# A change to a kernel

A Trainium2 kernel in Tile. Each change is traced through the code before it is run; then its result is given, and at the end why.

## The reference

~~~python
import jax, jax.numpy as jnp
from jax import lax
import numpy as np
D_MODEL = 1024
BATCH = 1
SEQ = 1024
DEPTH = 1
MIX_WIDTH = D_MODEL
SB_WIDTH = MIX_WIDTH // 2
SB_HEAD_DIM = 64
SB_HEADS = SB_WIDTH // SB_HEAD_DIM
HG_WIDTH = MIX_WIDTH - SB_WIDTH
HG_HEAD_DIM = 128
HG_HEADS = HG_WIDTH // HG_HEAD_DIM
D_FF = 2816
Q_BLOCK = 128
HG_CHUNK = 64
EPS = 1e-6
IN_WIDTHS = (SB_WIDTH, SB_WIDTH, SB_WIDTH, HG_WIDTH, HG_WIDTH, HG_WIDTH, HG_WIDTH)
IN_COLS = sum(IN_WIDTHS)
IN_SPLITS = tuple(int(s) for s in np.cumsum(IN_WIDTHS)[:-1])
kernel_name = "hybrid_stickbreak_hgrn2_macaron"
def rmsnorm(x, gain):
    xf = x.astype(jnp.float32)
    y = xf * lax.rsqrt(jnp.mean(xf * xf, axis=-1, keepdims=True) + EPS)
    return (y * gain.astype(jnp.float32)).astype(x.dtype)
def head_rmsnorm(o, gain, n_heads, head_dim):
    B, T, _ = o.shape
    of = o.astype(jnp.float32).reshape(B, T, n_heads, head_dim)
    of = of * lax.rsqrt(jnp.mean(of * of, axis=-1, keepdims=True) + EPS)
    return of.reshape(B, T, n_heads * head_dim) * gain.astype(jnp.float32)
def swiglu(h, w_gate, w_up, w_down):
    return (jax.nn.silu(h @ w_gate) * (h @ w_up)) @ w_down
def split_heads(a, n_heads, head_dim):
    B, T, _ = a.shape
    return a.reshape(B, T, n_heads, head_dim).transpose(0, 2, 1, 3)
def merge_heads(a):
    B, H, T, Dh = a.shape
    return a.transpose(0, 2, 1, 3).reshape(B, T, H * Dh)
def stick_breaking_attention(q, k, v):
    B, H, T, Dh = q.shape
    n_blocks = T // Q_BLOCK
    scale = Dh ** -0.5
    q_blocks = q.reshape(B, H, n_blocks, Q_BLOCK, Dh).transpose(2, 0, 1, 3, 4)
    key_pos = jnp.arange(T)
    def block(args):
        q_blk, blk_idx = args
        z = jnp.einsum('bhqd,bhkd->bhqk', q_blk, k) * scale
        q_pos = blk_idx * Q_BLOCK + jnp.arange(Q_BLOCK)
        causal = key_pos[None, :] < q_pos[:, None]
        log_beta = jax.nn.log_sigmoid(z)
        log_rest = jnp.where(causal, jax.nn.log_sigmoid(-z), 0.0)
        tail = lax.cumsum(log_rest, axis=3, reverse=True) - log_rest
        w = jnp.where(causal, jnp.exp(log_beta + tail), 0.0)
        return jnp.einsum('bhqk,bhkd->bhqd', w, v)
    out = lax.map(block, (q_blocks, jnp.arange(n_blocks)))
    return out.transpose(1, 2, 0, 3, 4).reshape(B, H, T, Dh)
def hgrn2_chunkwise(q, k, v, log_f):
    B, H, T, Dk = q.shape
    Dv = v.shape[-1]
    n = T // HG_CHUNK
    def to_chunks(a):
        return a.reshape(B, H, n, HG_CHUNK, a.shape[-1]).transpose(2, 0, 1, 3, 4)
    qc, kc, vc = to_chunks(q), to_chunks(k), to_chunks(v)
    bc = lax.cumsum(to_chunks(log_f), axis=3)
    idx = jnp.arange(HG_CHUNK)
    incl = (idx[:, None] >= idx[None, :])[:, :, None]
    def step(S, xs):
        q_c, k_c, v_c, b_c = xs
        diff = b_c[:, :, :, None, :] - b_c[:, :, None, :, :]
        decay = jnp.where(incl, jnp.exp(jnp.minimum(diff, 0.0)), 0.0)
        scores = jnp.einsum('bhtd,bhsd,bhtsd->bhts', q_c, k_c, decay)
        o_intra = jnp.einsum('bhts,bhsv->bhtv', scores, v_c)
        o_inter = jnp.einsum('bhtd,bhdv->bhtv', q_c * jnp.exp(b_c), S)
        b_last = b_c[:, :, -1:, :]
        S_new = jnp.exp(b_last[:, :, 0, :])[..., None] * S + jnp.einsum(
            'bhsd,bhsv->bhdv', k_c * jnp.exp(b_last - b_c), v_c)
        return S_new, o_intra + o_inter
    S0 = jnp.zeros((B, H, Dk, Dv), jnp.float32)
    _, o = lax.scan(step, S0, (qc, kc, vc, bc))
    return o.transpose(1, 2, 0, 3, 4).reshape(B, H, T, Dv)
def setup_inputs(seed: int = 0) -> dict:
    key = jax.random.key(seed)
    ks = jax.random.split(key, 20)
    f32 = jnp.float32
    def normal(k, shape, scale):
        return jax.random.normal(k, shape, f32) * scale
    def gain(k, shape):
        return 1.0 + 0.02 * jax.random.normal(k, shape, f32)
    return {
        "x": jax.random.normal(ks[0], (BATCH, SEQ, D_MODEL), f32),
        "ffn1_norm": gain(ks[1], (DEPTH, D_MODEL)),
        "ffn1_w_gate": normal(ks[2], (DEPTH, D_MODEL, D_FF), D_MODEL ** -0.5),
        "ffn1_w_up": normal(ks[3], (DEPTH, D_MODEL, D_FF), D_MODEL ** -0.5),
        "ffn1_w_down": normal(ks[4], (DEPTH, D_FF, D_MODEL), D_FF ** -0.5),
        "mix_norm": gain(ks[5], (DEPTH, D_MODEL)),
        "w_in": normal(ks[6], (DEPTH, D_MODEL, IN_COLS), D_MODEL ** -0.5),
        "sb_out_norm": gain(ks[7], (DEPTH, SB_WIDTH)),
        "hg_lower_bound_logits": normal(ks[8], (DEPTH + 1, HG_WIDTH), 0.1),
        "hg_out_norm": gain(ks[9], (DEPTH, HG_WIDTH)),
        "w_out": normal(ks[10], (DEPTH, MIX_WIDTH, D_MODEL), MIX_WIDTH ** -0.5),
        "ffn2_norm": gain(ks[11], (DEPTH, D_MODEL)),
        "ffn2_w_gate": normal(ks[12], (DEPTH, D_MODEL, D_FF), D_MODEL ** -0.5),
        "ffn2_w_up": normal(ks[13], (DEPTH, D_MODEL, D_FF), D_MODEL ** -0.5),
        "ffn2_w_down": normal(ks[14], (DEPTH, D_FF, D_MODEL), D_FF ** -0.5),
        "final_norm": gain(ks[15], (D_MODEL,)),
    }
def reference(x, ffn1_norm, ffn1_w_gate, ffn1_w_up, ffn1_w_down, mix_norm, w_in, sb_out_norm,
              hg_lower_bound_logits, hg_out_norm, w_out, ffn2_norm, ffn2_w_gate, ffn2_w_up,
              ffn2_w_down, final_norm):
    f32 = jnp.float32
    lower_bounds = lax.cumsum(jax.nn.softmax(hg_lower_bound_logits.astype(f32), axis=0), axis=0)
    for l in range(DEPTH):
        h = rmsnorm(x, ffn1_norm[l])
        x = x + 0.5 * swiglu(h, ffn1_w_gate[l], ffn1_w_up[l], ffn1_w_down[l])
        h = rmsnorm(x, mix_norm[l])
        proj = h @ w_in[l]
        q_sb, k_sb, v_sb, q_hg, f_hg, i_hg, g_hg = jnp.split(proj, IN_SPLITS, axis=-1)
        o_sb = stick_breaking_attention(split_heads(q_sb.astype(f32), SB_HEADS, SB_HEAD_DIM),
                                        split_heads(k_sb.astype(f32), SB_HEADS, SB_HEAD_DIM),
                                        split_heads(v_sb.astype(f32), SB_HEADS, SB_HEAD_DIM))
        o_sb = head_rmsnorm(merge_heads(o_sb), sb_out_norm[l], SB_HEADS, SB_HEAD_DIM)
        lb = lower_bounds[l]
        forget = lb + (1.0 - lb) * jax.nn.sigmoid(f_hg.astype(f32))
        q_h = jax.nn.silu(q_hg.astype(f32))
        o_hg = hgrn2_chunkwise(split_heads(q_h, HG_HEADS, HG_HEAD_DIM),
                               split_heads(1.0 - forget, HG_HEADS, HG_HEAD_DIM),
                               split_heads(i_hg.astype(f32), HG_HEADS, HG_HEAD_DIM),
                               split_heads(jnp.log(forget), HG_HEADS, HG_HEAD_DIM))
        o_hg = head_rmsnorm(merge_heads(o_hg), hg_out_norm[l], HG_HEADS, HG_HEAD_DIM) * jax.nn.silu(g_hg.astype(f32))
        mixed = jnp.concatenate([o_sb, o_hg], axis=-1).astype(x.dtype)
        x = x + mixed @ w_out[l]
        h = rmsnorm(x, ffn2_norm[l])
        x = x + 0.5 * swiglu(h, ffn2_w_gate[l], ffn2_w_up[l], ffn2_w_down[l])
    return rmsnorm(x, final_norm)
_drawn_inputs = setup_inputs
def setup_inputs(seed=0):
    import zlib
    import numpy as np
    out = dict(_drawn_inputs(seed))
    spreads = {}
    factors = {'ffn1_norm': 5.615,
     'mix_norm': 3.328,
     'sb_out_norm': 5.211,
     'hg_lower_bound_logits': 8.0,
     'hg_out_norm': 8.0,
     'ffn2_norm': 8.0,
     'final_norm': 2.863}
    for name, (base, spread) in spreads.items():
        noise = np.random.default_rng([zlib.crc32(name.encode()), seed]).standard_normal(out[name].shape)
        drawn = base * np.exp(spread * noise) if base else spread * noise
        out[name] = __import__('jax').numpy.asarray(drawn.astype(out[name].dtype))
    for name, factor in factors.items():
        out[name] = (out[name] * factor).astype(out[name].dtype)
    return out
~~~

## The kernel

This version passes the check below. Parts that the changes do not touch are left out, as marked.

~~~python
import itertools
from contextlib import ExitStack, nullcontext
import concourse.bass as bass
from concourse import mybir
from concourse.masks import make_identity
from concourse._compat import with_exitstack
F32 = mybir.dt.float32
F32R = mybir.dt.float32r
BF16 = mybir.dt.bfloat16
U8 = mybir.dt.uint8
AF = mybir.ActivationFunctionType
ALU = mybir.AluOpType
P = 128
T = 1024
D = 1024
DFF = 2816
HALF = 512
NKC = D // P
NF = DFF // P
# ... lines 20 to 22 left out
def hybrid_layer(ctx: ExitStack, tc, xT, gains, wg1, wu1, wd1, w_in, lbl, w_out, wg2, wu2, wd2, outT):
    nc = tc.nc
    const = ctx.enter_context(tc.tile_pool(name="const", bufs=1))
    xp = ctx.enter_context(tc.tile_pool(name="xp", bufs=18))
    hp = ctx.enter_context(tc.tile_pool(name="hp", bufs=16))
    nrm = ctx.enter_context(tc.tile_pool(name="nrm", bufs=1))
    fill = ctx.enter_context(tc.tile_pool(name="fill", bufs=1)).tile([P, 8], F32, name="fill")
    nc.gpsimd.memset(fill, 0.0)
    dram = ctx.enter_context(tc.tile_pool(name="spill", bufs=1, space=bass.MemoryType.DRAM))
    psn = ctx.enter_context(tc.tile_pool(name="psn", bufs=1, space=bass.MemoryType.PSUM))
    ps_pj = ctx.enter_context(tc.tile_pool(name="ps_pj", bufs=2, space=bass.MemoryType.PSUM))
    def halves(hf):
        return slice(hf * HALF, (hf + 1) * HALF)
    x = {}
    loaded = []
    def load_x(src, hf, c):
        t = xp.tile([P, HALF], F32, tag="x", name=f"x_{c}_{hf}")
        loaded[:] = [nc.sync.dma_start(t, src)]
# ... lines 41 to 48 left out
    nc.vector.memset(over_d, 1.0 / D)
# ... lines 50 to 61 left out
    def mixer_constants():
# ... lines 63 to 66 left out
        with tc.tile_pool(name="mtmp", bufs=1) as mp:
            for m, mask in masks.items():
# ... lines 69 to 75 left out
                for b in range(1, 4):
                    nc.gpsimd.tensor_tensor(t[:, :16], t[:, :16], t[:, 16 * b:16 * b + 16], op=ALU.add)
                nc.gpsimd.tensor_copy(mask, t[:, :16])
            nc.gpsimd.tensor_copy(same, ident[:, :32])
            for b in range(1, 4):
                nc.gpsimd.tensor_tensor(same, same, ident[:, 32 * b:32 * b + 32], op=ALU.add)
    def lower_bound():
        t = nrm.tile([P, 24], F32, tag="rs", name="lexp", bufs=2)
        lexp, lmax = t[:, :8].rearrange("p (r c) -> p r c", r=2), t[:, 8:12]
        nc.vector.tensor_tensor(lmax, lb_in[:, 0], lb_in[:, 1], op=ALU.max)
        for r in range(2):
            nc.vector.tensor_tensor(lexp[:, r], lb_in[:, r], lmax, op=ALU.subtract)
        tc.keep_in_program_order(nc.scalar.activation(lexp, lexp, AF.Exp))
        nc.vector.tensor_tensor(lmax, lexp[:, 0], lexp[:, 1], op=ALU.add)
        nc.vector.reciprocal(lmax, lmax)
        nc.vector.tensor_tensor(lb, lexp[:, 0], lmax, op=ALU.mult)
        nc.vector.tensor_scalar(omlb, lb, -1.0, 1.0, op0=ALU.mult, op1=ALU.add)
    def split(dH, dL, src, eng=None):
        nc.scalar.copy(dH, src)
        (eng or nc.vector).tensor_tensor(dL, src, dH.bitcast(F32), op=ALU.subtract)
    def mm3(ps, w, a, first, last):
        nc.tensor.matmul(ps, lhsT=w[0], rhs=a[0], start=first, stop=False)
        nc.tensor.matmul(ps, lhsT=w[0], rhs=a[1], start=False, stop=False)
        pe(nc.tensor.matmul(ps, lhsT=w[1], rhs=a[0], start=False, stop=last))
    class Weights:
        def __init__(self, stack, raw, units, width, raws=None):
            self.raw = raws or stack.enter_context(tc.tile_pool(name="raw", bufs=raw))
            self.unit = stack.enter_context(tc.tile_pool(name="unit", bufs=units))
            self.width = width
        def load(self, src):
            r = self.raw.tile([P, self.width], F32, tag="raw", name="raw")
            nc.sync.dma_start(r, src)
            H = self.unit.tile([P, self.width], F32R, tag="uH", name="uH")
            L = self.unit.tile([P, self.width], F32R, tag="uL", name="uL")
            split(H, L, r)
            return H, L
    sq_acc = {}
    scratch = []
# ... lines 114 to 138 stand in the diff
        last_pe[:] = [ins.ins]
    def in_turn():
        return tc.issue_after(last_pe[0]) if last_pe else nullcontext()
    def follow(steps):
        with in_turn():
            next(steps, None)
    def rms_of(tiles):
        ps = psn.tile([P, HALF], F32, tag="pn", name="pn")
        at = 0
        for sumsq, sel, w in tiles:
            for i in range(sumsq.shape[-1] // P):
                pe(nc.tensor.matmul(ps[:, at:at + w], lhsT=sumsq[:, i * P:(i + 1) * P], rhs=sel,
                                    start=True, stop=True))
                at += w
        r = nrm.tile([P, 24], F32, tag="rs", name="rs", bufs=2)
        nc.scalar.activation(r[:, :at], ps[:, :at], AF.Sqrt, bias=eps)
        nc.vector.reciprocal(r[:, :at], r[:, :at])
        return r[:, :at]
    def spread(r, w):
        ps = psn.tile([P, HALF], F32, tag="pn", name="pr")
        if w == 2:
            R = square_tile().rearrange("p (i w d) -> p i w d", w=2, d=64)
            nc.vector.tensor_copy(R, r.rearrange("p (i w) -> p i w", w=2).unsqueeze(3).broadcast_to([P, 4, 2, 64]))
            R = R.rearrange("p i w d -> p i (w d)")
        for i in range(r.shape[-1] // w):
            src = r[:, i:i + 1].broadcast_to([P, P]) if w == 1 else R[:, i]
            pe(nc.tensor.transpose(ps[:, i * P:(i + 1) * P], src, ident))
        return ps
    def row_rstd(hf, cols=slice(0, HALF)):
        r = rms_of([(sq_acc[hf][:, cols], over_d, 1)])
        yield
        yield spread(r, 1)[:, :cols.stop - cols.start]
    h = {}
    def gain_h(hf, c, g0):
        g = gn[:, g0 + c:g0 + c + 1]
        H = hp.tile([P, HALF], F32R, tag="hH", name="hH")
        L = hp.tile([P, HALF], F32R, tag="hL", name="hL")
        nc.scalar.mul(H, x[c, hf], g)
        nc.vector.scalar_tensor_tensor(L, x[c, hf], g, H.bitcast(F32), op0=ALU.mult, op1=ALU.subtract)
        h[c, hf] = (H, L)
    rstd = {}
    def keep_rstd(hf, pool):
        rstd[hf] = pool.tile([P, HALF], F32, tag="c", name="rstd")
        nc.scalar.copy(rstd[hf], list(row_rstd(hf))[1])
    def norm_h(hf, g0, cols=slice(0, HALF), eng=None):
        for r in row_rstd(hf, cols):
            yield
        for c in range(NKC):
            if cols.start == 0:
                h[c, hf] = [hp.tile([P, HALF], F32R, tag=n, name=n) for n in ("hH", "hL")]
            t = xp.tile([P, HALF], F32, tag="x", name="hf")[:, cols]
            nc.vector.scalar_tensor_tensor(t, x[c, hf][:, cols], gn[:, g0 + c:g0 + c + 1], r,
                                           op0=ALU.mult, op1=ALU.mult)
            split(h[c, hf][0][:, cols], h[c, hf][1][:, cols], t, eng(c) if eng else None)
            yield
    def sqrt_table():
        t = nrm.tile([P, 1], F32, tag="one", name="one")
        tc.keep_in_program_order(nc.scalar.activation(t, eps, AF.Sqrt))
# ... lines 197 to 206 stand in the diff
            def bank():
                if next(turns):
                    return ps_pj.tile([P, HALF], F32, tag="pj", name="acc")
                return acc.tile([P, HALF], F32, tag="acc", name="acc")
            def vec():
                return ap.tile([P, HALF], F32, tag="c", name="c")
            def load(src):
                r = raws.tile([P, 2 * HALF], F32, tag="raw", name="raw")
                nc.sync.dma_start(r, src)
                return r
            def entry(src, pool=None, eng=None):
                p, tH, tL = (hx, "bH", "bL") if pool is hx else (unit, "uH", "uL")
                H = p.tile([P, HALF], F32R, tag=tH, name=tH)
                L = p.tile([P, HALF], F32R, tag=tL, name=tL)
                split(H, L, src, eng)
# ... lines 222 to 232 stand in the diff
            def plain_mm(ps, e, hf, k):
                mm3(ps, cols4(e[k // 4], k), h[k, hf], k == 0, k == NKC - 1)
            def plain_out(ps, hf):
                s = vec()
                nc.vector.tensor_tensor(s, ps[0], rstd[hf], op=ALU.mult)
                nc.scalar.activation(s, s, AF.Silu)
                a = vec()
                nc.vector.tensor_tensor(a, ps[1], rstd[hf], op=ALU.mult)
                nc.vector.tensor_tensor(a, s, a, op=ALU.mult)
                return finish_act(a)
            def normal(t, c, hf):
                nc.vector.scalar_tensor_tensor(t, x[c, hf], gn[:, g0 + c:g0 + c + 1], rstd[hf],
                                               op0=ALU.mult, op1=ALU.mult)
            def block(name, k, src, eng=None):
                p, tH, tL = (hx, "bH", "bL") if name in ("11", "21", "22") else (hp, "hH", "hL")
                B[name, k] = [p.tile([P, HALF], F32R, tag=t, name=t) for t in (tH, tL)]
                split(*B[name, k], src, eng)
            raw = {}
            def blocks_one():
                for c in range(NKC):
                    name, k = ("11", "21")[c // 4], c % 4
                    raw[name, k] = hp.tile([P, HALF], F32, tag="hH" if c < 4 else "hL", name="b" + name)
                    normal(raw[name, k], c, one)
# ... lines 256 to 262 stand in the diff
                    normal(b12, k, two)
                    normal(b22, k + 4, two)
                    less(b11, b12, b11)
                    block("1", k, b11)
                    less(b12, b22, b12)
                    block("22", k, b22)
                    less(b22, b22, b11)
                    block("2", k, b22)
                    block("3", k, b12, nc.vector)
                    less(b22, b21, b22)
                    block("4", k, b22, nc.vector)
            def combine(r0, r1):
                a11, a12, a21, a22 = r0[:, :HALF], r0[:, HALF:], r1[:, :HALF], r1[:, HALF:]
                tt = nc.gpsimd.tensor_tensor
                e = {"11": entry(a11), "12": entry(a12), "22": entry(a22)}
                tt(a22, a21, a22, op=ALU.add)
                tt(a21, a11, a21, op=ALU.subtract)
                tt(a11, a22, a11, op=ALU.subtract)
                e["s2"] = entry(a11)
                tt(a12, a12, a11, op=ALU.subtract)
                e["s3"] = entry(a21)
                e["s1"] = entry(a22)
                e["s4"] = entry(a12)
                return e
            def seven(r0, r1, done):
                e = combine(r0, r1)
                def product(a, b):
                    ps = bank()
                    for k in range(4):
                        mm3(ps, cols4(e[a], k), B[b, k], k == 0, k == 3)
                    return ps
                def add(out, a, ps):
                    nc.vector.tensor_tensor(out, a, ps, op=ALU.add)
                u2, c11, u3, c21 = [vec() for _ in range(4)]
                nc.scalar.copy(u2, product("11", "11"))
                add(c11, u2, product("12", "21"))
                done((0, one), c11)
                p4 = product("22", "4")
                add(u2, u2, product("s2", "2"))
                add(u3, u2, product("s3", "3"))
                add(c21, u3, p4)
                done((1, one), c21)
                p5 = product("s1", "1")
                add(u3, u3, p5)
                done((1, two), u3)
# ... lines 308 to 341 stand in the diff
                        nc.sync.dma_start(r, src[i][:, u * HALF:(u + 1) * HALF])
                        return entry(r, hx if i else None)
                    GU = prepare(first_weights, ap)
                    As = {}
                    for hf in order:
                        if hf == one and prepare is first_h:
                            ps = {i: (bank(), bank()) for i in range(2)}
                            for i, ks in ((0, (0, 1)), (1, (0, 1)), (0, (2,)), (1, (2,)), (0, (3,)), (1, (3,)),
                                          (0, (4,)), (1, (4,)), (0, (5,)), (1, (5,)), (0, (6, 7)), (1, (6, 7))):
                                for k in ks:
                                    for m in range(2):
                                        plain_mm(ps[i][m], GU[i][m], hf, k)
                            for i in range(2):
                                As[i, hf] = plain_out(ps[i], hf)
                        else:
                            for i in range(2):
                                ps = (bank(), bank())
                                for k in range(NKC):
                                    for m in range(2):
                                        plain_mm(ps[m], GU[i][m], hf, k)
                                As[i, hf] = plain_out(ps, hf)
# ... lines 363 to 397 stand in the diff
    for _ in range(5):
        nc.tensor.matmul(ps[:, :256], lhsT=warm[:, :P], rhs=warm, start=True, stop=True)
    mixer_constants()
    def first_h(weights, pool):
        GU = {}
        def part(u):
            for i in range(2):
                for m, src in enumerate((wg1, wu1)):
                    GU.setdefault((i, m), []).append(weights(i, u, src))
                if u == 0 and i == 0:
                    chunk(0, 1)
# ... lines 409 to 415 stand in the diff
        chunk(0, 3)
        part(1)
        for c in range(4, NKC):
            chunk(0, c)
        keep_rstd(0, pool)
        for c in range(NKC):
            chunk(1, c)
# ... lines 423 to 430 stand in the diff
    ffn(wg1, wu1, wd1, (0, 1), first_h, spill, first_norm, [slice(0, HALF)], 0, (1, 0, 1, 0, 0, 0, 0))
    QS, KS, VI, QG, FG, GG = 0, 8, 16, 32, 40, 48
    o = {}
    def head_norms(items, meanwhile=None):
        tiles = []
        for ot, rec, gcol, gate in items:
            s = square_tile()
            nc.scalar.activation(s, ot, AF.Square)
            tiles.append((s, over_hg, 1) if rec else (s, over_sb, 2))
        r = rms_of(tiles)
        if meanwhile:
            meanwhile()
        at = 0
        for (ot, rec, gcol, gate), (_, _, w) in zip(items, tiles):
            ps = spread(r[:, at:at + 4 * w], w)
            at += 4 * w
            nc.vector.scalar_tensor_tensor(ot, ot, gn[:, gcol:gcol + 1], ps, op0=ALU.mult, op1=ALU.mult)
            if gate is not None:
                nc.vector.tensor_tensor(ot, ot, gate, op=ALU.mult)
    with ExitStack() as mix:
        scratch.append((mix.enter_context(tc.tile_pool(name="sqp", bufs=1)), "sq"))
        W = Weights(mix, 3, 5, 512)
        ps_z = mix.enter_context(tc.tile_pool(name="ps_z", bufs=2, space=bass.MemoryType.PSUM))
        ps_tp = mix.enter_context(tc.tile_pool(name="ps_tp", bufs=2, space=bass.MemoryType.PSUM))
        ps_po = mix.enter_context(tc.tile_pool(name="ps_po", bufs=1, space=bass.MemoryType.PSUM))
        mx = ExitStack()
        mp = mx.enter_context(tc.tile_pool(name="mp", bufs=2))
        def project(units, steps=None, at=()):
            wss = [[W.load(w_in[unit + i]) for i in range(2)] for unit in units]
            for hf in range(2):
                pss = [ps_tp.tile([P, HALF], F32, tag="tp", name="tp") if steps and hf else
                       ps_pj.tile([P, HALF], F32, tag="pj", name="pj") for _ in units]
                for k in range(NKC):
                    cs = slice((k % 4) * P, (k % 4 + 1) * P)
                    with in_turn() if steps else nullcontext():
                        for ws, ps in zip(wss, pss):
                            mm3(ps, [w[:, cs] for w in ws[k // 4]], h[k, hf], k == 0, k == NKC - 1)
                    if steps and (hf or k in at or k > at[-1]):
                        follow(steps)
                yield hf, pss
        ab = [(a, slice(64 * a, 64 * a + 64), slice(64 - 64 * a, 128 - 64 * a)) for a in range(2)]
        def split_q(ps, out):
            S = [mp.tile([P, HALF], F32R, tag="qkH", name="q", bufs=9) for _ in range(2)]
            for a, rows, other in ab:
                nc.scalar.mul(S[a][rows], ps[rows], 0.125)
            for a, rows, other in ab:
                nc.vector.scalar_tensor_tensor(S[a][other], ps[rows], 0.125, S[a][rows].bitcast(F32),
                                               op0=ALU.mult, op1=ALU.subtract)
            out.append(S)
        def split_k(ps, out):
            D = [mp.tile([P, HALF], F32R, tag="qkH", name="k", bufs=9) for _ in range(2)]
            L = [mp.tile([P, HALF], F32R, tag="qkL", name="kL", bufs=5) for _ in range(2)]
            for a, rows, other in ab:
                nc.scalar.copy(D[a][rows], ps[rows])
                nc.vector.tensor_tensor(L[a][rows], ps[rows], D[a][rows].bitcast(F32), op=ALU.subtract)
            for a, rows, other in ab:
                nc.scalar.copy(D[a][other], ps[rows])
                nc.vector.tensor_tensor(L[a][other], ps[rows], D[a][rows].bitcast(F32), op=ALU.subtract)
            out.append((D, L))
# ... lines 490 to 492 left out
        def project_vi(p, vs, vg):
            ws = [W.load(w_in[VI + 4 * p + i]) for i in range(4)]
            for b2 in range(4):
                ps = ps_pj.tile([P, 2, 256], F32, tag="pj", name="pv")
                for i in range(2):
                    b = 2 * b2 + i
                    ts = slice((b % 4) * P, (b % 4 + 1) * P)
                    for k in range(NKC):
                        cs = slice((k % 2) * 256, (k % 2 + 1) * 256)
                        H, L = h[k, b // 4]
                        mm3(ps[:, i], (H[:, ts], L[:, ts]), [w[:, cs] for w in ws[k // 2]], k == 0, k == NKC - 1)
# ... lines 504 to 506 left out
                t = mp.tile([P, 2, P], F32, tag="vg", name="vg", bufs=5)
                nc.scalar.copy(t, ps[:, :, P:256])
                vg += [t[:, 0], t[:, 1]]
                yield
        def stick(q, k, a, j):
            out = {}
            S = q[j // 4][a]
            qc = slice((j % 4) * P, (j % 4 + 1) * P)
            carry = None
            for kh in range(j // 4, 2):
# ... lines 517 to 521 left out
                H, L = k[kh][0][a], k[kh][1][a]
# ... lines 523 to 528 left out
                rest = mp.tile([P, HALF], F32, tag="rest", name="rest", bufs=3)
# ... lines 530 to 541 left out
        def attend(p, q, k, vs, hfs=(0, 1)):
            for hf in hfs:
                ot = xp.tile([P, HALF], F32, tag="x", name="o_sb")
                ov = ot.rearrange("p (q j t) -> p q j t", q=2, j=2)
                for a in range(2):
                    rows = slice(64 * a, 64 * a + 64)
                    po = ps_po.tile([P, HALF], F32, tag="po", name="po", bufs=1)
                    for qp in (2 * hf, 2 * hf + 1):
# ... lines 550 to 553 left out
                        for m in range(qp, 4):
                            tp = ps_tp.tile([P, HALF], F32, tag="tp", name="tp")
                            H = mp.tile([P, HALF], F32R, tag="wH", name="wH")
                            L = mp.tile([P, HALF], F32R, tag="wL", name="wL")
# ... lines 558 to 583 left out
        def project_silu(unit, tags, bufs=(None, None)):
# ... lines 585 to 601 left out
        def scan_half(F, K, Q, out):
            tots = half_tile("tots", bufs=1)
            tot = {1: F}
            at, m = 0, 1
# ... lines 606 to 615 left out
            def blocks32(out, query):
                for i in range(4):
                    for b in range(4):
                        at = i * P + 32 * b
# ... lines 620 to 627 left out
            while m < P:
# ... lines 629 to 636 left out
                else:
                    ps = ps_z.tile([P, 4, m], F32, tag="z", name="sc_ps")
                    for i in range(4):
                        for b in range(m // 32, 4, 2 if m == 32 else 1):
                            at = i * P + 32 * b
# ... lines 642 to 664 left out
        def out_half(p, hf, K, Q, sc, tot, vg, later):
# ... lines 666 to 670 left out
            S = mp.tile([P, 4, P], F32, tag="S", name="S")
            last = 1 if hf == 0 else 0
# ... lines 673 to 694 left out
        for hf, (pq, pk) in project([QS, KS], norm_h(1, 8, eng=lambda c: nc.gpsimd if c % 2 else nc.vector), (1, 3)):
# ... lines 696 to 702 left out
        def mix_in(c, hf):
            H = hp.tile([P, HALF], F32R, tag="hH", name="mH")
            L = hp.tile([P, HALF], F32R, tag="hL", name="mL")
# ... lines 706 to 739 left out
        ws = {}
# ... lines 741 to 745 left out
        for _ in range(4):
            weights()
        take_o(3)
        def first_outs():
            for c in range(NKC):
                for hf in (1, 0):
                    load_x(xs[c, :, halves(hf)], hf, c)
                    with in_turn():
                        project_out(0, c, hf, ws[0, c])
                    if hf == 0:
                        weights()
                    yield
        def squares(c, hf):
            gain_h(hf, c, 16)
            sq_accum(hf, c)
        def last_out(c, hf):
            project_out(1, c, hf, ws[1, c])
# ... lines 763 to 767 left out
        for n, _ in enumerate(attend(3, q, k, vs, (1, 0))):
            next(scan)
            for _ in range({0: 1, 2: 1, 4: 1, 6: 1, 8: 1, 9: 1, 10: 1, 11: 1, 12: 1, 13: 1, 14: 1, 15: 1}.get(n, 0)):
# ... lines 771 to 778 left out
        list(scan)
        early = (c for c in range(3))
        def more(n, m):
            for _ in range(n):
                for c in early:
                    project_out(1, c, 1, ws[1, c])
                    break
            for _ in range(m):
# ... lines 787 to 797 left out
        W2 = Weights(mix, 0, 8 - 3, 512, W.raw)
        for c in range(3, NKC):
            ws[1, c] = W2.load(w_out[2 * c + 1])
        for c in range(3, NKC):
            last_out(c, 1)
        for c in range(NKC):
            last_out(c, 0)
    def second_h(weights, pool):
        with tc.issue_after(loaded[0].ins):
            GU = [[[weights(i, u, src) for u in range(2)] for src in (wg2, wu2)] for i in range(2)]
        for hf in (1, 0):
            keep_rstd(hf, pool)
        return GU
    def finish(hf, cols):
        for r in row_rstd(hf, cols):
            yield
        last = hf == 0 and cols.stop == HALF
        on_pool = (0, 3, 6) if last else range(0, NKC, 2)
        pool, tag = scratch[-1]
        R = pool.tile([P, HALF], F32, tag=tag, name="R")[:, cols]
        nc.scalar.copy(R, r)
        n = cols.stop - cols.start
        tokens = slice(hf * HALF + cols.start, hf * HALF + cols.stop)
        for c in range(NKC):
            xt = x[c, hf][:, cols]
            g = gn[:, 32 + c:33 + c]
            if last and c % 2 == 0:
                pair = pool.tile([P, 2, n], F32, tag=tag, name="pair")
            to = pair[:, c % 2] if last else xt
            if c in on_pool:
                nc.scalar.mul(xt, xt, g)
                nc.gpsimd.tensor_tensor(to, xt, R, op=ALU.mult)
            else:
                nc.vector.scalar_tensor_tensor(to, xt, g, r, op0=ALU.mult, op1=ALU.mult)
            if not last:
                nc.sync.dma_start(outT[c, :, tokens], xt)
            elif c % 2:
# ... lines 835 to 841 stand in the diff
    import concourse.bacc as bacc
    import concourse.tile as tile
    from concourse.bass_utils import run_bass_kernel_spmd
    a = {k: np.asarray(v) for k, v in inputs.items()}
    def cols(w):
        n = w.shape[1] // P
        return np.ascontiguousarray(w.reshape(NKC, P, n, P).transpose(2, 1, 0, 3)).reshape(n, P, 1024)
    def half_units(u):
        return np.ascontiguousarray(u.reshape(-1, P, 2, 512).transpose(0, 2, 1, 3)).reshape(-1, P, 512)
    def wide(v, i):
        vi = np.stack([v.reshape(4, 2, P, 4, P), i.reshape(4, 2, P, 4, P)], axis=4)
        return np.ascontiguousarray(vi.transpose(3, 0, 2, 1, 4, 5)).reshape(16, P, 512)
    def vec(v):
        return v.reshape(-1, P).T
    w_in = a["w_in"][0]
    parts = [w_in[:, 512 * i:512 * (i + 1)] for i in range(7)]
    w_out = a["w_out"][0].reshape(2, 4, P, D).transpose(1, 0, 2, 3).reshape(D, D)
    arrays = {
        "in_x_dram": np.ascontiguousarray(a["x"][0][::-1].T).reshape(NKC, P, T),
        "in_gains_dram": np.ascontiguousarray(np.concatenate(
            [vec(a["ffn1_norm"][0]), vec(a["mix_norm"][0]), vec(a["ffn2_norm"][0]), vec(a["sb_out_norm"][0]),
             vec(a["hg_out_norm"][0]), vec(a["final_norm"])], axis=1)),
        "in_wg1_dram": cols(a["ffn1_w_gate"][0]),
        "in_wu1_dram": cols(a["ffn1_w_up"][0]),
        "in_wd1_dram": np.ascontiguousarray(a["ffn1_w_down"][0]).reshape(NF, P, D),
# ... lines 867 to 872 left out
        "in_wd2_dram": np.ascontiguousarray(a["ffn2_w_down"][0]).reshape(NF, P, D),
# ... lines 874 to 877 left out
    args.append(nc.dram_tensor("out_0_dram", (NKC, P, T), F32, kind="ExternalOutput").ap())
# ... lines 879 to 881 left out
    y = r.results[0]["out_0_dram"].reshape(D, T).T[::-1]
    return np.ascontiguousarray(y)[None]
~~~

## The check

Each version is built for the chip and then run in the instruction-level simulator with its race detector on. The run must end, and the outputs must be finite and agree with the reference within bounds. A version can fail by a data race, a semaphore race, a deadlock, NaN or inf, wrong values, a read of memory that it has not written, or a refusal by the build. The simulator fills memory that was never written with NaN and refuses most reads of bytes that still belong to an earlier tile. Tile gives a tile its slot at its first write; tiles of one tag take their slots in the order in which the code first writes them, while other ready work may be reordered; a deadlock over slots is found when the kernel is built. The race detector takes semaphore waits and drains, with what follows from them, as order. Queue order serves between TensorE's matmuls and transposes, except in the row-tile case below; on another engine it does not order a compute instruction's write after an earlier compute instruction's read, whatever the distance. It also counts as data races, when nothing orders them, two engines on one PSUM bank and 32-partition quadrant, reads included; two matmuls from different row tiles of one tiling mode into one bank and quadrant; and two Pool instructions in which different Q7 cores both read or both write the same 16 partitions, the cores being counted from each operand's start partition. A wait on an engine's compute instruction covers its earlier compute instructions. Most reads of SBUF or PSUM bytes last written under another tensor's name are refused, padding included.

## Change 1, to the kernel above

~~~diff
--- before.py
+++ after.py
@@ -114,25 +114,26 @@
     def square_tile(cols=slice(0, HALF)):
         pool, tag = scratch[-1]
         return pool.tile([P, HALF], F32, tag=tag, name="sq")[:, cols]
-    def sq_accum(hf, c, eng=None, cols=slice(0, HALF), two=False):
-        if c == 0 and cols.start == 0:
+    def sq_accum(hf, c, eng=None, cols=slice(0, HALF), turn=None):
+        two, turn = turn is not None, c if turn is None else turn
+        if turn == 0 and cols.start == 0:
             sq_acc[hf] = xp.tile([P, HALF], F32, tag="x", name="acc")
         acc = sq_acc[hf][:, cols]
-        if two and c == 4:
+        if two and turn == 4:
             sq_acc["late"] = square_tile()
-        if two and c >= 4:
+        if two and turn >= 4:
             late = sq_acc["late"][:, cols]
-        if two and c == NKC - 1:
+        if two and turn == NKC - 1:
             nc.vector.tensor_tensor(acc, acc, late, op=ALU.add)
-        s = acc if c == 0 else late if two and c == 4 else square_tile(cols)
+        s = acc if turn == 0 else late if two and turn == 4 else square_tile(cols)
         nc.scalar.activation(s, x[c, hf][:, cols], AF.Square)
         if not two:
             if c > 0:
                 (eng or nc.vector).tensor_tensor(acc, acc, s, op=ALU.add)
-        elif 0 < c < 4:
+        elif 0 < turn < 4:
             nc.gpsimd.tensor_tensor(acc, acc, s, op=ALU.add)
-        elif c > 4:
-            into = acc if c == NKC - 1 else late
+        elif turn > 4:
+            into = acc if turn == NKC - 1 else late
             nc.vector.tensor_tensor(into, into, s, op=ALU.add)
     last_pe = []
     def pe(ins):
@@ -197,10 +198,10 @@
     def ffn(wg, wu, wd, order, prepare, on_x, on_half, pieces, g0, shared):
         one, two = order
         with ExitStack() as st:
-            raws = st.enter_context(tc.tile_pool(name="raw", bufs=3))
+            raws = st.enter_context(tc.tile_pool(name="raw", bufs=6))
             unit = st.enter_context(tc.tile_pool(name="unit", bufs=4))
             hx = st.enter_context(tc.tile_pool(name="hx", bufs=12))
-            ap = st.enter_context(tc.tile_pool(name="ap", bufs=7))
+            ap = st.enter_context(tc.tile_pool(name="ap", bufs=16))
             acc = st.enter_context(tc.tile_pool(name="acc", bufs=5, space=bass.MemoryType.PSUM))
             turns = itertools.cycle(shared)
             scratch.append((ap, "c"))
@@ -222,11 +223,8 @@
                 return H, L
             def cols4(e, k):
                 return [t[:, k % 4 * P:(k % 4 + 1) * P] for t in e]
-            def finish_act(a, pool=None):
-                if pool is hp:
-                    H, L = [hp.tile([P, HALF], F32R, tag=t, name=t) for t in ("hH", "hL")]
-                else:
-                    H, L = [ap.tile([P, HALF], F32R, tag=t, name=t, bufs=4) for t in ("aH", "aL")]
+            def finish_act(a):
+                H, L = [ap.tile([P, HALF], F32R, tag="c", name=t) for t in ("aH", "aL")]
                 split(H, L, a)
                 return H, L
             B = {}
@@ -256,7 +254,7 @@
                     block(name, k, raw[name, k])
             def blocks_two():
                 def less(o, a, b):
-                    nc.gpsimd.tensor_tensor(o, a, b, op=ALU.subtract)
+                    nc.vector.tensor_tensor(o, a, b, op=ALU.subtract)
                 for k in range(4):
                     b11, b21 = raw["11", k], raw["21", k]
                     b12, b22 = [xp.tile([P, HALF], F32, tag="x", name=n) for n in ("b12", "b22")]
@@ -308,34 +306,123 @@
                 add(u2, u2, p5)
                 add(u2, u2, product("s4", "22"))
                 done((0, two), u2)
-            def gate_up(f0, pool=None):
-                S, As = {}, {}
+            def gate_up(f0):
+                S, a = {}, {}
                 def gate(key, t):
                     nc.scalar.activation(t, t, AF.Silu)
                     S[key] = t
                 def up(key, t):
                     nc.vector.tensor_tensor(t, S[key], t, op=ALU.mult)
-                    As[f0 % 4 + key[0], key[1]] = finish_act(t, pool)
+                    a[key] = t
                 seven(load(wg[f0]), load(wg[f0 + 1]), gate)
                 seven(load(wu[f0]), load(wu[f0 + 1]), up)
-                return As
-            def down(Ds, As, fs, hf, chunks, on_x=None, cols=slice(0, HALF), steps=None, at=()):
-                for c in chunks:
-                    ps = bank()[:, cols]
-                    with in_turn() if steps else nullcontext():
-                        for i in fs:
-                            w, a = cols4(Ds[i, c // 4], c), As[i, hf]
-                            mm3(ps, w, (a[0][:, cols], a[1][:, cols]), i == fs[0], i == fs[-1])
-                    xt = x[c, hf][:, cols]
-                    done = nc.vector.scalar_tensor_tensor(xt, ps, 0.5, xt, op0=ALU.mult, op1=ALU.add)
-                    if on_x is not None:
-                        with tc.issue_after(done.ins):
-                            on_x(hf, c, cols)
-                    if steps and (c in at or c > at[-1]):
-                        follow(steps)
-            for f0 in range(0, NF - 2, 2):
-                last = f0 + 4 >= NF
-                fs = [f0 % 4, f0 % 4 + 1]
+                return a
+            TWOS = (NF // 2 - 1) // 2
+            acts = {(name, j): dram.tile([2, P, HALF], F32, name=f"a{name}_{g0}_{j}")
+                    for name in ("11", "21", "22", "1", "2", "3", "4") for j in range(TWOS)}
+            sums = [dram.tile([2, 2, P, D], F32, name=f"w_{g0}_{j}") for j in range(TWOS)]
+            wd_by_pair = wd.rearrange("(n i) p d -> i p n d", i=2)
+            def keep_operands(n, a):
+                tt = nc.gpsimd.tensor_tensor
+                j, i = divmod(n, 2)
+                def keep(name, t):
+                    nc.sync.dma_start(acts[name, j][i], t)
+                b11, b12, b21, b22 = a[0, one], a[0, two], a[1, one], a[1, two]
+                keep("11", b11)
+                keep("21", b21)
+                t = {name: vec() for name in ("1", "2", "4")}
+                tt(t["1"], b12, b11, op=ALU.subtract)
+                keep("1", t["1"])
+                tt(b12, b22, b12, op=ALU.subtract)
+                keep("3", b12)
+                keep("22", b22)
+                tt(t["2"], b22, t["1"], op=ALU.subtract)
+                keep("2", t["2"])
+                tt(t["4"], b21, t["2"], op=ALU.subtract)
+                keep("4", t["4"])
+            def keep_weights(n):
+                tt = nc.gpsimd.tensor_tensor
+                j, i = divmod(n, 2)
+                r0, r1 = [load(wd[2 * n + 2 + m]) for m in range(2)]
+                a11, a12, a21, a22 = r0[:, :HALF], r1[:, :HALF], r0[:, HALF:], r1[:, HALF:]
+                tt(a22, a21, a22, op=ALU.add)
+                tt(a21, a11, a21, op=ALU.subtract)
+                tt(a11, a22, a11, op=ALU.subtract)
+                tt(a12, a12, a11, op=ALU.subtract)
+                nc.sync.dma_start(sums[j][i, 0], r0)
+                nc.sync.dma_start(sums[j][i, 1], r1)
+            def operands(w, a, twos):
+                own, i, half = {"11": (True, 0, 0), "12": (True, 1, 0), "22": (True, 1, 1), "s2": (False, 0, 0),
+                                "s3": (False, 0, 1), "s4": (False, 1, 0), "s1": (False, 1, 1)}[w]
+                for j in twos:
+                    rw, ra = [raws.tile([P, 2, HALF], F32, tag="raw", name="raw") for _ in range(2)]
+                    if own:
+                        src = wd_by_pair[i, :, 2 * j + 1:2 * j + 3, halves(half)]
+                    else:
+                        src = sums[j][:, i, :, halves(half)].rearrange("n p d -> p n d")
+                    nc.sync.dma_start(rw, src)
+                    nc.sync.dma_start(ra, acts[a, j].rearrange("n p t -> p n t"))
+                    for n in range(2):
+                        yield entry(rw[:, n], hx, nc.gpsimd), entry(ra[:, n], hx)
+            def down_seven(on_x, on_half):
+                def product(w, a, twos=range(TWOS), steps=None, at=()):
+                    pss = [bank() for _ in range(4)]
+                    for n, (ws, bs) in enumerate(operands(w, a, twos)):
+                        with in_turn() if steps else nullcontext():
+                            for c in range(4):
+                                mm3(pss[c], cols4(ws, c), bs, n == 0, n == 2 * len(twos) - 1)
+                        if steps and (n in at or n > at[-1]):
+                            follow(steps)
+                    return enumerate(pss)
+                def half_onto(out, ps):
+                    return nc.vector.scalar_tensor_tensor(out, ps, 0.5, out, op0=ALU.mult, op1=ALU.add)
+                def onto(c, hf, t):
+                    return nc.gpsimd.tensor_tensor(x[c, hf], x[c, hf], t, op=ALU.add)
+                whole = slice(0, HALF)
+                def ready(done, hf, c, turn, cols=whole):
+                    with tc.issue_after(done.ins):
+                        on_x(hf, c, cols, turn)
+                u = {}
+                for c, ps in product("11", "11"):
+                    u[c] = vec()
+                    nc.scalar.mul(u[c], ps, 0.5)
+                    onto(c, one, u[c])
+                for c, ps in product("12", "21"):
+                    ready(half_onto(x[c, one], ps), one, c, c)
+                for c, ps in product("22", "4"):
+                    half_onto(x[c + 4, one], ps)
+                for c, ps in product("s2", "2"):
+                    half_onto(u[c], ps)
+                    onto(c, two, u[c])
+                for c, ps in product("s3", "3"):
+                    half_onto(u[c], ps)
+                    ready(nc.vector.tensor_tensor(x[c + 4, one], x[c + 4, one], u[c], op=ALU.add), one, c + 4, c + 4)
+                    onto(c + 4, two, u[c])
+                steps = on_half(one, whole)
+                for c, ps in product("s1", "1", steps=steps, at=(6, 8)):
+                    half_onto(x[c, two], ps)
+                    ready(half_onto(x[c + 4, two], ps), two, c + 4, c)
+                for c, ps in product("s4", "22", range(TWOS - 2), steps, (0,)):
+                    half_onto(x[c, two], ps)
+                list(steps)
+                rest = list(operands("s4", "22", range(TWOS - 2, TWOS)))
+                steps = None
+                for i, cols in enumerate(pieces):
+                    for c in range(4):
+                        ps = bank()[:, cols]
+                        with in_turn() if steps else nullcontext():
+                            for n, (ws, bs) in enumerate(rest):
+                                mm3(ps, cols4(ws, c), [t[:, cols] for t in bs], n == 0, n == len(rest) - 1)
+                        xt = x[c, two][:, cols]
+                        ready(nc.vector.scalar_tensor_tensor(xt, ps, 0.5, xt, op0=ALU.mult, op1=ALU.add),
+                              two, c, c + 4, cols)
+                        if steps and c > 1:
+                            follow(steps)
+                    if steps:
+                        list(steps)
+                    steps = on_half(two, cols)
+                list(steps)
+            for f0 in range(0, NF, 2):
                 if f0 == 0:
                     def first_weights(i, u, src):
                         r = vec()
@@ -363,35 +450,28 @@
                         if hf == one:
                             blocks_one()
                     blocks_two()
+                    Ds = {}
+                    for i in range(2):
+                        r = load(wd[i])
+                        for u in range(2):
+                            Ds[i, u] = entry(r[:, u * HALF:(u + 1) * HALF])
+                    for u in range(2):
+                        for hf in order:
+                            for c in range(4 * u, 4 * u + 4):
+                                ps = bank()
+                                for i in range(2):
+                                    mm3(ps, cols4(Ds[i, u], c), As[i, hf], i == 0, i == 1)
+                                nc.vector.scalar_tensor_tensor(x[c, hf], ps, 0.5, x[c, hf],
+                                                               op0=ALU.mult, op1=ALU.add)
                 else:
                     if f0 == 4 and prepare is first_h:
                         lower_bound()
-                    As = gate_up(f0)
-                if last:
-                    As.update(gate_up(f0 + 2, hp))
-                    fs = fs + [(f + 2) % 4 for f in fs]
-                Ds = {}
-                for n, i in enumerate(fs):
-                    r = load(wd[f0 + n])
-                    for u in range(2):
-                        Ds[i, u] = entry(r[:, u * HALF:(u + 1) * HALF], hx if last else None, nc.gpsimd)
-                if not last:
-                    for u in range(2):
-                        for hf in order:
-                            down(Ds, As, fs, hf, range(4 * u, 4 * u + 4))
-                    continue
-                sqrt_table()
-                down(Ds, As, fs, one, range(NKC), on_x)
-                steps = on_half(one, slice(0, HALF))
-                down(Ds, As, fs, two, range(NKC), on_x, pieces[0], steps, (1, 3))
-                for cols in pieces[1:]:
-                    done, steps = steps, on_half(two, pieces[0])
-                    list(done)
-                    down(Ds, As, fs, two, range(NKC), on_x, cols, steps, (2, 3))
-                    list(steps)
-                for _ in on_half(two, pieces[-1]):
-                    pass
-                list(steps)
+                    a = gate_up(f0)
+                    with in_turn():
+                        keep_weights(f0 // 2 - 1)
+                    keep_operands(f0 // 2 - 1, a)
+            sqrt_table()
+            down_seven(on_x, on_half)
     warm = xp.tile([P, HALF], F32, tag="x", name="warm")[:, :256]
     nc.vector.memset(warm, 0.0)
     ps = psn.tile([P, HALF], F32, tag="pn", name="warm_ps")
@@ -409,7 +489,7 @@
         def chunk(hf, c):
             load_x(xT[c, :, halves(hf)], hf, c)
             gain_h(hf, c, 0)
-            sq_accum(hf, c, nc.gpsimd)
+            sq_accum(hf, c, nc.vector if hf else nc.gpsimd)
         chunk(0, 0)
         part(0)
         chunk(0, 2)
@@ -423,8 +503,8 @@
         keep_rstd(1, pool)
         return [[GU[i, m] for m in range(2)] for i in range(2)]
     xs = dram.tile([NKC, P, T], F32, name="xs")
-    def spill(hf, c, cols):
-        sq_accum(hf, c, cols=cols, two=True)
+    def spill(hf, c, cols, turn):
+        sq_accum(hf, c, cols=cols, turn=turn)
         nc.sync.dma_start(xs[c, :, hf * HALF + cols.start:hf * HALF + cols.stop], x[c, hf][:, cols])
     def first_norm(hf, cols):
         return norm_h(0, 8, cols, lambda c: nc.gpsimd if c % 2 else nc.vector) if hf == 0 else iter(())
@@ -835,7 +915,7 @@
                 nc.sync.dma_start(outT[c - 1:c + 1, :, tokens].rearrange("c p t -> p c t"), pair)
             yield
     ffn(wg2, wu2, wd2, (1, 0), second_h,
-        lambda hf, c, cols: sq_accum(hf, c, cols=cols, two=True), finish,
+        lambda hf, c, cols, turn: sq_accum(hf, c, cols=cols, turn=turn), finish,
         [slice(0, 256), slice(256, HALF)], 16, (0, 0, 0, 0, 1, 0, 1))
 def kernel(**inputs):
     import numpy as np
~~~

### Trace

1. The hunks, in order.
 - `sq_accum`: `two=` becomes `turn=`, so the accumulation position is separate from the chunk `c`. It touches the `x`-tag `acc`, the `late` square tile and Pool/Vector adds.
 - `ffn` pools: `raws` 3 to 6 slots of 4 KiB; `ap` tag `c` 7 to 16 slots of 2 KiB.
 - `finish_act`: H and L move from `aH`/`aL` (4 each) to tag `c`.
 - `blocks_two`: `less` goes from Pool to Vector.
 - `gate_up` returns plain products; new DRAM tiles `acts` and `sums`; new `keep_operands`, `keep_weights`, `operands`, `down_seven`; `down` goes.
 - Main loop: pair 0 is multiplied down at once; pairs 1 to 10 are stored and `down_seven` follows.
 - `first_h`, `spill` and the lambda: engine choice and the new argument.

2. Space. In the ffn scope: `xp` 18x2 = 36 KiB, `hp` two tags 16x2 = 64, `raw` 6x4 = 24, `unit` 2x4x2 = 16, `hx` 2x12x2 = 48, `ap` 16x2 = 32. Sum 220 KiB = 225,280 bytes, plus small constants. Formerly 36+64+12+16+48+14+16 = 206 KiB. The Trainium skill's SBUF page gives 224 KiB active and about 208 after a 16 KiB descriptor scratch. Does 220 exceed the limit? All printed DMAs are on `nc.sync`, which needs no software ring, and the lines that build the core object (874 to 881) are left out.

3. A second measure is the mixer scope, which passes. Printed there: `xp` and `hp` 100, `W` 6+20, `sqp` 2, `qkH` 18, `qkL` 10, `vg` 5, `rest` 6, `wH`/`wL` 8, `S` 4, `tots` about 2: 181 KiB. The unprinted tiles (scan F, K, Q, the rest of `stick`, score tiles) add to this and plausibly carry it past 208, which would mean the scratch is reduced in the left-out lines. That is not proven. Under 224 the new total fits with nearly 4 KiB for constants (gains 160 B, identity 512 B, masks, `rs` tiles). The space question stays as the main open risk.

4. `sq_accum`. Half `one`: `product("12","21")` gives c 0..3, turn 0..3; `s3` gives c 4..7, turn 4..7. Turn 0 makes `acc`, 1 to 3 add on Pool, 4 makes `late`, 5 and 6 add into `late`, 7 folds `late` and adds the last square. Half `two`: c+4 with turn c over the whole width, then c with turn c+4 per piece. With 256-wide pieces, turn 4 makes a fresh `late` and reads only the same `cols`. `cols.start == 0` holds at turn 0. Every byte read is written first. Plain callers have `turn = c`, so they are unchanged.

5. Are the `x` values final when squared and spilled? x[c,one] needs 11·11 + 12·21: `onto` from product 11, then `half_onto` at 12, then `ready`. x[c+4,one] needs u3 + 22·4: p4 was added earlier, u3 comes in the `ready` line. x[c+4,two] = u3 + s1·1: `onto(c + 4, two, u[c])`, then `ready` at s1. x[c,two] = u2 + s1·1 + s4·22: `onto(c, two, u[c])` comes before `s3` changes `u[c]`, then s1, three pairs-of-two of s4, then `rest`. These match the four outputs of `seven`.

6. Signs. `keep_operands`: "1" = b12-b11, "3" = b22-b12, "2" = b22-"1", "4" = b21-"2". `blocks_two`: `less(b22, b21, b22)` is also b21-"2". `keep_weights` repeats `combine`: s1 = a21+a22, s3 = a11-a21, s2 = s1-a11, s4 = a12-s2. r0 then holds s2|s3 and r1 holds s4|s1; the `operands` table reads s2 (0,0), s3 (0,1), s4 (1,0), s1 (1,1). Here a12 = `r1[:, :HALF]` is output half 0 and contraction half 1, which fits B's `a[1, one]` as b21. Values close.

7. Indices. NF = 22, so TWOS = 5. f0 = 2 gives n = 0, `wd[2]`, `wd[3]`, j,i = 0,0; f0 = 20 gives n = 9, `wd[20]`, `wd[21]`, j,i = 4,1. The own read `2 * j + 1:2 * j + 3` is pairs 1..2 up to 9..10, in bounds. Both sides of each copy are [128, 2, 512]. Each DRAM tile has both i written by f0 = 20, before `down_seven`. Names carry `g0`, so the two ffn calls differ.

8. In-place hazards in `keep_operands`: b12 is read for "1", then overwritten as "3" and only then stored; b11, b21, b22 stay intact. `up` overwrites c11, c21, u3, u2 only after their last use in `seven`. Tile orders each store against slot reuse and each DRAM read after its stores by completion semaphores, as the DMA page requires; the printed `xs` already goes through DRAM in this pool.

9. Slots of tag `c`. At pair 0: 2 rstd, up to 8 As, 2 temporaries: 12. Next `gate_up`: 4 S plus 4 new beside 8 As: 16, and the As are freed by the down matmuls printed before it. Then 4 results, 3 differences and 8 of the next pair: 15, freed by DMAs that wait on nothing later. In `down_seven`: 4 `u`, `late`, squares, `R` and `pair`. No circular wait.

10. Other slots. `hx`: B holds 12 until the last `seven`; then operands take 2 per step, and `rest` holds 8 of 12. `unit` holds the 4 Ds, freed before `combine` needs them in product order. `hp` blocks are dead before `norm_h` writes. Tag `x`: 16 + acc0, then `hf` at s1's n = 9 takes the 18th, and acc1 takes acc0's slot, whose last reader, `rms_of`, ran at n = 6. No cycle.

11. PSUM: `bank()` cycles seven banks (2 `pj`, 5 `acc`), `psn` is the eighth. A product holds four and they are evacuated before the next needs them twice over. `psn` serves `rms_of`, then `spread`; `list(steps)` finishes one half before the next `on_half`. Each group starts with `n == 0` and stops at 9, 5 or 3, one group per bank, so no `first_mm` clears another group.

12. TensorE order: does `rms_of` at n = 6 wait on a later matmul? It needs the `s3` squares, and those matmuls precede `s1`. `in_turn` around `keep_weights` traces no TensorE instruction, so it adds no edge. `ready` is always given a Vector instruction that is traced before its block, so its edge runs forward.

13. Legality: Pool instructions (`onto`, `tt`, the `split` tail) have SBUF operands only; PSUM is read by Vector with one PSUM input, or by Scalar. All start at partition 0. `less` on Vector changes engine only. The extra block level acts on three-pass split operands, so rounding stays near fp32.

14. Weighing: arithmetic, indices, slots and banks close. The riskiest new access is the read of `acts`/`sums` from DRAM, closed by the stores in `keep_operands` and `keep_weights` for all n = 0..9 into tracked tiles. What remains is the 220 KiB total, which passes only if the left-out setup frees the scratch; step 3 makes that likelier than not. A pass is expected, with a refusal for space as the alternative.

Verdict before the run: it passes the check (chance of passing: 71 in 100).

### Result

The version passed the check.

## Why change 1 passed

A near version gave wrong values:

~~~text
output 0 (1, 1024, 1024): relative error 1.262e+00 (under 2e-2 is asked for); farthest at (0, 344, 520): -8.826896667480469 for 10.16244125366211
~~~

From that version to this one:

~~~diff
--- before.py
+++ after.py
@@ -255,5 +255,5 @@
             def blocks_two():
                 def less(o, a, b):
-                    nc.gpsimd.tensor_tensor(o, a, b, op=ALU.subtract)
+                    nc.vector.tensor_tensor(o, a, b, op=ALU.subtract)
                 for k in range(4):
                     b11, b21 = raw["11", k], raw["21", k]
@@ -353,6 +353,6 @@
                 nc.sync.dma_start(sums[j][i, 1], r1)
             def operands(w, a, twos):
-                own, i, half = {"11": (True, 0, 0), "12": (True, 1, 0), "22": (True, 1, 1), "s1": (False, 0, 0),
-                                "s3": (False, 0, 1), "s4": (False, 1, 0), "s2": (False, 1, 1)}[w]
+                own, i, half = {"11": (True, 0, 0), "12": (True, 1, 0), "22": (True, 1, 1), "s2": (False, 0, 0),
+                                "s3": (False, 0, 1), "s4": (False, 1, 0), "s1": (False, 1, 1)}[w]
                 for j in twos:
                     rw, ra = [raws.tile([P, 2, HALF], F32, tag="raw", name="raw") for _ in range(2)]
@@ -397,8 +397,8 @@
                 for c, ps in product("s3", "3"):
                     half_onto(u[c], ps)
-                    ready(onto(c + 4, one, u[c]), one, c + 4, c + 4)
+                    ready(nc.vector.tensor_tensor(x[c + 4, one], x[c + 4, one], u[c], op=ALU.add), one, c + 4, c + 4)
                     onto(c + 4, two, u[c])
                 steps = on_half(one, whole)
-                for c, ps in product("s1", "1", steps=steps, at=(3, 5)):
+                for c, ps in product("s1", "1", steps=steps, at=(6, 8)):
                     half_onto(x[c, two], ps)
                     ready(half_onto(x[c + 4, two], ps), two, c + 4, c)
@@ -455,5 +455,5 @@
                         r = load(wd[i])
                         for u in range(2):
-                            Ds[i, u] = entry(r[:, u * HALF:(u + 1) * HALF], None, nc.gpsimd)
+                            Ds[i, u] = entry(r[:, u * HALF:(u + 1) * HALF])
                     for u in range(2):
                         for hf in order:
@@ -468,5 +468,6 @@
                         lower_bound()
                     a = gate_up(f0)
-                    keep_weights(f0 // 2 - 1)
+                    with in_turn():
+                        keep_weights(f0 // 2 - 1)
                     keep_operands(f0 // 2 - 1, a)
             sqrt_table()
@@ -489,5 +490,5 @@
             load_x(xT[c, :, halves(hf)], hf, c)
             gain_h(hf, c, 0)
-            sq_accum(hf, c, nc.gpsimd)
+            sq_accum(hf, c, nc.vector if hf else nc.gpsimd)
         chunk(0, 0)
         part(0)
~~~

The easiest place to break is the `operands` table, which must agree with the layout that `keep_weights` stores. That function runs in place: `tt(a22, a21, a22, op=ALU.add)` makes s1 in the right half of `r1`, and `tt(a11, a22, a11, op=ALU.subtract)` makes s2 in the left half of `r0`. So `sums` holds s2|s3 in row 0 and s4|s1 in row 1. The passing entries `"s2": (False, 0, 0)` and `"s1": (False, 1, 1)` match that, and the names match `combine`.

The near version had these two entries exchanged. Its `product("s2", "2")` multiplied the s1 weights and its `product("s1", "1")` the s2 weights. Both slices have the same shape, are written and are in bounds, so nothing was refused and the result stayed finite. The wrong s2 product enters `u`, and through it three of the four output blocks; the wrong s1 product enters both `two` blocks. Later stages mix this into everything, which fits the relative error of 1.262. The deciding rule, that a stored slice must be read under the name that the arithmetic gave it, comes from the code. The swap alone was not run.

On a chip. No chip run of this version is shown, and a pass in the simulator leaves that open.

The trace in hindsight. The forecast was right. Step 6 decided it: it derived the s2|s3 and s4|s1 layout from `keep_weights` and compared all four entries of the table, exactly where the near version failed. The totals of 220 KiB, 206 KiB and 181 KiB recount correctly, as do the pair indices up to 9..10 and the last group steps 9, 5 and 3. Steps 2, 3 and 14 left the space budget open because the setup lines are left out, and step 3 guessed at unprinted mixer tiles; the pass settles that 220 KiB and the constants fit this build. It also settles for the simulator the slot and PSUM reuse of steps 9 to 11.

To carry over. When in-place sums are stored and later fetched through a table of positions, derive what each half holds after the last in-place operation and compare every table entry with it. Equal shapes mean a swapped pair shows only as wrong values.
